# A change to a kernel

A Trainium2 kernel in Tile for eight cores. Each change is traced through the code before it is run; then its result is given, and at the end why.

## The inputs

From the reference program:

~~~python
D_MODEL = 1024
BATCH = 1
SEQ = 256
DEPTH = 2
GRID_W = 64
CTX_LEN = 256
HEAD_DIM = 64
N_HEADS_A = 8
N_KV_A = 2
N_HEADS_B = 8
N_KV_B = 2
BRANCH_WIDTH = 512
CONV_K = 3
WINDOW = 128
Q_BLOCK = 128
N_BRANCH = 3
N_EXPERTS = 16
EXPERT_HIDDEN = 1024
CAPACITY_FACTOR = 2
ROPE_BASE = 10000.0
EPS = 1e-6
NEG_INF = -1e30
KV_A = N_KV_A * HEAD_DIM
KV_B = N_KV_B * HEAD_DIM
KV_END = 2 * KV_A + 2 * KV_B
OFF_QA = KV_END
OFF_QB = OFF_QA + N_HEADS_A * HEAD_DIM
OFF_CONV = OFF_QB + N_HEADS_B * HEAD_DIM
OFF_GATE = OFF_CONV + 3 * BRANCH_WIDTH
PROJ_WIDTH = OFF_GATE + N_BRANCH * D_MODEL
kernel_name = "hybrid_parallel_gqa_window_shortconv_ecmoe_dit"
_drawn_inputs = setup_float32
def setup_float32(seed: int = 0) -> dict:
    key = jax.random.key(0)
    ks = jax.random.split(key, 22)
    D = D_MODEL
    def nrm(k, shape, scale):
        return jax.random.normal(k, shape, jnp.float32) * scale
    return {
        "x": nrm(ks[0], (BATCH, SEQ, D), 1.0),
        "c": nrm(ks[1], (BATCH, D), 1.0),
        "ctx": nrm(ks[2], (BATCH, CTX_LEN, D), 1.0),
        "c_ctx": nrm(ks[3], (D,), 1.0),
        "w_ada": nrm(ks[4], (DEPTH, D, 6 * D), 0.5 * D ** -0.5),
        "b_ada": nrm(ks[5], (DEPTH, 6 * D), 0.02),
        "g_mix": 1.0 + nrm(ks[6], (DEPTH, D), 0.02),
        "g_ffn": 1.0 + nrm(ks[7], (DEPTH, D), 0.02),
        "w_in": nrm(ks[8], (DEPTH, D, PROJ_WIDTH), D ** -0.5),
        "qg_a": 1.0 + nrm(ks[9], (DEPTH, HEAD_DIM), 0.02),
        "kg_a": 1.0 + nrm(ks[10], (DEPTH, HEAD_DIM), 0.02),
        "qg_b": 1.0 + nrm(ks[11], (DEPTH, HEAD_DIM), 0.02),
        "kg_b": 1.0 + nrm(ks[12], (DEPTH, HEAD_DIM), 0.02),
        "sink_b": nrm(ks[13], (DEPTH, N_HEADS_B), 0.5),
        "conv_w": nrm(ks[14], (DEPTH, CONV_K, BRANCH_WIDTH), CONV_K ** -0.5),
        "w_branch": nrm(ks[15], (DEPTH, N_BRANCH, BRANCH_WIDTH, D), BRANCH_WIDTH ** -0.5),
        "w_out": nrm(ks[16], (DEPTH, D, D), D ** -0.5),
        "w_router": nrm(ks[17], (DEPTH, D, N_EXPERTS), D ** -0.5),
        "w_e_gate": nrm(ks[18], (DEPTH, N_EXPERTS, D, EXPERT_HIDDEN), D ** -0.5),
        "w_e_up": nrm(ks[19], (DEPTH, N_EXPERTS, D, EXPERT_HIDDEN), D ** -0.5),
        "w_e_down": nrm(ks[20], (DEPTH, N_EXPERTS, EXPERT_HIDDEN, D), EXPERT_HIDDEN ** -0.5),
    }
def setup_float32(seed=0):
    import zlib
    import numpy as np
    out = dict(_drawn_inputs(seed))
    spreads = {}
    factors = {'ctx': 2.706,
     'g_mix': 4.532,
     'g_ffn': 6.314,
     'qg_a': 22.165,
     'kg_a': 23.655,
     'qg_b': 27.698,
     'kg_b': 31.77,
     'sink_b': 8.0}
    for name, (base, spread) in spreads.items():
        noise = np.random.default_rng([zlib.crc32(name.encode()), seed]).standard_normal(out[name].shape)
        drawn = base * np.exp(spread * noise) if base else spread * noise
        out[name] = __import__('jax').numpy.asarray(drawn.astype(out[name].dtype))
    for name, factor in factors.items():
        out[name] = (out[name] * factor).astype(out[name].dtype)
    return out
def setup_inputs():
    return {k: jnp.asarray(v).astype(jnp.bfloat16) for k, v in setup_float32(0).items()}
~~~

## The kernel

This version passes the check below. Parts that the changes do not touch are left out, as marked.

~~~python
import ml_dtypes
import numpy as np
import concourse.bass as bass
from concourse import mybir
BF = mybir.dt.bfloat16
F16 = mybir.dt.float16
F32 = mybir.dt.float32
ALU = mybir.AluOpType
ACT = mybir.ActivationFunctionType
AX = mybir.AxisListType
EIGHT = ("core_a", "core_b", "hbm")
EPS = 1e-6
# ... lines 13 to 18 left out
R1 = 22.0
# ... lines 20 to 37 left out
def _tables():
    t = {}
    eye = np.eye(128, dtype=np.float32)
    blk = np.zeros((128, 128), np.float32)
# ... lines 42 to 79 left out
def kernel(tc, ins, outs):
    nc = tc.nc
    V, S, G, PE, SY = nc.vector, nc.scalar, nc.gpsimd, nc.tensor, nc.sync
# ... lines 83 to 85 left out
    ET = mybir.EngineType
    with (
        tc.sbuf_pool(name="per", bufs=1) as per,
        tc.sbuf_pool(name="wx", bufs=NSLOT) as wxp,
# ... lines 90 to 96 stand in the diff
        def lbank(shape, dt=F32):
            return pp.tile(shape, dt, name="lo", tag="lo", bufs=2)
        def P(shape, dt, name):
# ... lines 100 to 102 left out
        hold = []
        bulk = []
        def release(us, after=None):
            if after is not None:
                hold.append(after)
            while bulk and us > 0:
                cost, fn = bulk.pop(0)
                fn()
                us -= cost
        def later(out, in_, cost):
            bulk.append((cost, lambda: wdma(out, in_, cost)))
        def wdma(out, in_, cost=0.79):
# ... lines 115 to 121 left out
            paced.append((i, cost))
            while hold:
                tc.add_manual_dep(i.ins, hold.pop().ins.name, DEP, reason="hold")
            return i
        cT = P([128, 2], BF, "cT")
        S.dma_start(out=cT[:, 0:1], in_=ins["c"].rearrange("a d -> d a"))
        SY.dma_start(out=cT[:, 1:2], in_=ins["c_ctx"][:].unsqueeze(1))
        identb = P([128, 128], BF, "identb")
        S.dma_start(out=identb[:], in_=T["idb"][:, :])
# ... lines 131 to 137 stand in the diff
        xin = wk.tile([128, 4, 128], BF, name="xin", tag="mg")
        SY.dma_start(out=xin[:, 0:2, :], in_=ins["x"][0].rearrange("(i p) d -> p i d", p=128))
        SY.dma_start(out=xin[:, 2:4, :], in_=ins["ctx"][0].rearrange("(i p) d -> p i d", p=128))
        SY.dma_start(out=wa[0][0][:, 0:2048], in_=ins["w_ada"][0][:, 0:2048])
        mask = P([128, 2, 256], BF, "mask")
        gml = P([128, 2, 2], BF, "gml")
        SY.dma_start(out=gml[:, :, 0], in_=ins["g_mix"].rearrange("l d -> d l"))
        bad = P([128, 12], BF, "bad")
        SY.dma_start(out=bad[:], in_=ins["b_ada"].rearrange("l (v s d) -> s d (l v)", v=6, s=8)[bass.ds(pid, 1)].squeeze(0))
        w_in = ins["w_in"]
        def alloc_mixer(l):
            w = {}
            w["q"] = wwp.tile([128, 8, 128], BF, name="wq")
            w["k"] = wwp.tile([128, 8, 64], BF, name="wkk")
            w["v"] = wwp.tile([128, 8, 64], BF, name="wv")
            w["cv"] = wwp.tile([128, 3, 8, 64], BF, name="wcv")
            w["g"] = wwp.tile([128, 3, 8, 128], BF, name="wg")
            w["b"] = wwp.tile([128, 2, 4, 128], BF, name="wb")
            w["c"] = wwp.tile([128, 8, 128], BF, name="wc")
            w["o"] = wwp.tile([128, 8, 128], BF, name="wo")
            return w
        def mixer_qkv(l, w, f):
            wl = w_in[l].rearrange("(k p) f -> p k f", p=128)
            kc = (pid // 4) * 256 + ((pid // 2) % 2) * 64
            f(w["q"][:], wl[:, :, bass.ds(512 + pid * 128, 128)], 1.46)
            f(w["k"][:], wl[:, :, bass.ds(kc, 64)], 0.73)
            f(w["v"][:], wl[:, :, bass.ds(kc + 128, 64)], 0.73)
        def mixer_rest(l, w):
            wl = w_in[l].rearrange("(k p) f -> p k f", p=128)
            for j in (1, 2, 0):
                later(w["cv"][:, j], wl[:, :, bass.ds(1536 + 512 * j + pid * 64, 64)], 0.73)
            for j in (2, 0, 1):
                later(w["g"][:, j], wl[:, :, bass.ds(3072 + 1024 * j + pid * 128, 128)], 1.46)
            wb = ins["w_branch"][l]
            for hf in range(2):
                later(w["c"][hf * 64:(hf + 1) * 64], wb[2].rearrange("(R p) f -> p R f", p=64)[:, :, bass.ds(pid * 128, 128)], 0.73)
            for j in range(2):
                later(w["b"][:, j], wb[j].rearrange("(R p) f -> p R f", p=128)[:, :, bass.ds(pid * 128, 128)], 0.73)
            later(w["o"][:], ins["w_out"][l].rearrange("(R p) f -> p R f", p=128)[:, :, bass.ds(pid * 128, 128)], 1.46)
# ... lines 177 to 179 left out
        ident16, blk, rot_f, cos_t, sin_t = t16[:, 0:128], t16[:, 128:256], t16[:, 256:384], t16[:, 384:640], t16[:, 640:896]
        pc = P([128, 387], F32, "pc")
        core, jcol, ident32 = pc[:, 0:2], pc[:, 2:3], pc[:, 259:387]
        own = [pc[0:32, 3:131], pc[0:16, 131:259]]
# ... lines 184 to 186 left out
        sel = [selt[:, 0:8], selt[0:16, 8:16]]
# ... lines 188 to 196 left out
        def late_loads():
            G.dma_start(out=mask[:], in_=T["maskb"][bass.ds(pidg // 4, 1)].squeeze(0).rearrange("p (a b) -> p a b", a=2))
            G.dma_start(out=sinkr[:], in_=ins["sink_b"].rearrange("l (g h) -> g l h", h=2)[bass.ds(pidg % 4, 1)].broadcast_to([128, 2, 2]))
            for hf in range(2):
                G.dma_start(out=cvw[hf * 64:(hf + 1) * 64], in_=ins["conv_w"].rearrange("l j d -> d l j"))
            G.dma_start(out=gml[:, :, 1], in_=ins["g_ffn"].rearrange("l d -> d l"))
            G.dma_start(out=wr[:], in_=ins["w_router"].rearrange("l d e -> d l e"))
# ... lines 204 to 209 stand in the diff
                    later(wa[l][i][:, o:o + 1024], ins["w_ada"][l][:, c0 + h * 1024:c0 + (h + 1) * 1024], 0.78)
        onesb = P([128, 1], BF, "onesb")
        G.memset(onesb[:], 1.0)
# ... lines 213 to 231 left out
        lall = [r8(lbuf, 100), r8(lbuf, 50)]
        x2all = [xbuf[:], r8(xbuf[:].rearrange("p R f -> p (R f)"), 256)]
        fall = mbuf[:, 0:4].rearrange("p R f -> p (R f)").bitcast(BF).rearrange("p (i R d) -> p i R d", i=2, R=8)
        shared = [mA, mB[0], mB[1], shr, shr2, ss8, xbuf, obuf, cbuf, mbuf]
        with tc.collective(replica_groups=[list(range(8))], shared_outs=[b[:] for b in shared], sems=NSEM) as cc:
            sems = iter(cc.sems)
            def xchg(dst, src, **kw):
                s = next(sems)
                cc.remote_dma_broadcast_einops(dst, src, remote_sem=s, **kw)
                cc.wait_inc(s, 16, acquire=[dst])
# ... lines 242 to 244 left out
            xres = P([128, 512], F32, "xres")
# ... lines 246 to 255 left out
            def send_ss2(a, b_, sq):
                n = b_ - a
                bs = bank([128, 512])
# ... lines 259 to 291 left out
            def mk_rstd(rstd, a, b_):
                br = bank([128, 512])
                PE.matmul(br[:, 0:b_ - a], ones8[:], ss8[:, a:b_], start=True, stop=True)
                S.activation(rstd[:, a:b_], br[:, 0:b_ - a], ACT.Ln, bias=eps[:])
                S.activation(rstd[:, a:b_], rstd[:, a:b_], ACT.Exp, scale=-0.5)
# ... lines 297 to 309 left out
            own16 = P([32, 2, 128], F16, "own16")
# ... lines 311 to 348 left out
            def ada_units(l):
                m0, n = ((16, 32), (0, 48))[l]
                pB = wk.tile([128, 48, 4], F32, name="pB", tag="rq", bufs=2)
                b = lbank([128, 48, 4])
                for m in range(n):
                    PE.matmul(b[:, m, :], wac(l, m0 + m), s4[:], start=True, stop=True)
                    if m == n - 1:
                        V.tensor_copy(pB[:, 0:n, :], b[:, 0:n, :])
                        xchg(mB[l][:], pB[:, 0:n].rearrange("p (v s) c -> p v s c", s=8), rearrange="R p v S c -> S p R v c")
                    if m % 8 == 7:
                        yield
            shp = P([128, 2, 3], F32, "shp")
            def ada_fold(l):
                if l == 0:
                    fold(mod[:, 2:6, :], mB[0], 4, 2)
                    V.tensor_copy(shp[:, :, 0], mod[:, 3, :])
                    xchg(shr[:, :, :, 0], shp[:, :, 0], repeat="R p c -> S p R c")
                else:
                    fold(mod[:, 6:12, :], mB[1], 6, 6)
                    V.tensor_copy(shp[:, :, 1], mod[:, 6, :])
                    V.tensor_copy(shp[:, :, 2], mod[:, 9, :])
                    xchg(shr2[:], shp[:, :, 1:3], repeat="R p c i -> S p R c i")
                    mkgain(g1, 1, 0)
                V.tensor_scalar(out=gt1h[:, l, :], in0=mod[:, l * 6 + 2, :], scalar1=0.5, scalar2=None, op0=ALU.mult)
                mkgain(g2, l, 1)
            def warm(n, after=None):
                b = lbank([128, 512])
                for _ in range(n):
                    i = PE.matmul(b[:], ident16, t16[:, 0:512], start=True, stop=True)
                    if after is not None:
                        tc.add_manual_dep(i.ins, after.ins.name, DEP, reason="warm")
                        after = None
            wex = {}
            order = [(nm, e, h) for e in range(2) for nm in ("w_e_gate", "w_e_up") for h in range(2)]
# ... lines 383 to 387 left out
                        wex[key] = wxp.tile([128, 4, 1024], BF, name="wx", tag="wx")
                    wdma(wex[key][:, f % 4, :], src[:, f, :])
                bulk.append((0.79, go))
            def load_experts(l, items):
                for nm, e, h in items:
                    for g in range(4):
                        load_chunk(l, nm, e, h * 4 + g)
            DOWN = [[(e, f) for f in range(8) for e in range(2)],
                    [(e, h * 4 + f) for f in range(4) for h in range(2) for e in range(2)]]
            def load_down(l, items):
                for e, f in items:
                    load_chunk(l, "w_e_down", e, f)
            load_experts(0, order)
            release(R0, xgi)
            def prologue(w):
                sh16 = wk.tile([128, 8, 2], F16, name="sh16", tag="sh16")
                V.tensor_copy(sh16[:], shr2[:, :, :, 0])
                bb = lbank([128, 16])
                for k in range(8):
                    PE.matmul(bb[:, 0:2], w["q"][:, k, :], sh16[:, k, :], start=(k == 0), stop=(k == 7))
                for k in range(8):
                    for h in range(2):
                        PE.matmul(bb[h * 64:(h + 1) * 64, 2:4], w["k"][:, k, :], sh16[:, k, :], start=(k == 0), stop=(k == 7))
                pb = wk.tile([128, 4], F32, name="pb", tag="pb")
# ... lines 412 to 424 stand in the diff
                parts = [(0, 256, 0), (256, 512, 1)] if l == 0 else [(0, 128, 0), (128, 256, 0)]
                xa = xbuf
# ... lines 427 to 433 stand in the diff
                    pbc = wk.tile([128, 4], F32, name="pbc", tag="pbc")
                    pbg = wk.tile([128, 6], F32, name="pbg", tag="pbg")
                    def conv_bias():
                        bb = lbank([128, 16])
                        for j in range(3):
                            for k in range(8):
                                PE.matmul(bb[0:64, j:1 + j], w["cv"][:, j, k, :], sh16[:, k, 0:1], start=(k == 0), stop=(k == 7))
                        V.tensor_copy(pbc[0:64, 0:3], bb[0:64, 0:3])
                    def gate_bias(j):
                        bb = lbank([128, 16])
                        for k in range(8):
                            PE.matmul(bb[:, 0:2], w["g"][:, j, k, :], sh16[:, k, :], start=(k == 0), stop=(k == 7))
                        V.tensor_scalar(out=pbg[:, 2 * j:2 * j + 2], in0=bb[:, 0:2], scalar1=0.5, scalar2=None, op0=ALU.mult)
# ... lines 447 to 452 stand in the diff
                    def __init__(u, qi, st):
                        u.qi, u.st, u.sl = qi, st, slice(st * 256, (st + 1) * 256)
                    def proj(u):
                        u.ps = bank([128, 512])
                        for k in range(8):
                            if u.qi == 0:
                                PE.matmul(u.ps[:, 0:256], w["q"][:, k, :], xa[:, k, u.sl], start=(k == 0), stop=(k == 7))
                            else:
                                for h in range(2):
# ... lines 462 to 468 stand in the diff
                        else:
                            S.activation(sq[:], u.ps[:, 0:256], ACT.Square, scale=1.0 / 16)
                        u.sq = sq
                    def blk(u):
                        u.p2 = bank([128, 512])
                        PE.matmul(u.p2[:, 0:256], blk, u.sq[:], start=True, stop=True)
                    def norm(u):
                        c = 2 * u.qi + u.st
                        rq = wk.tile([128, 256], F32, name="rq", tag="rq", bufs=2)
                        S.activation(rq[:], u.p2[:, 0:256], ACT.Ln, bias=eps[:])
                        S.activation(rq[:], rq[:], ACT.Exp, scale=-0.5)
                        o = qo if u.qi == 0 else ko
                        qn = wk.tile([128, 256], F16, name="qn", tag="qn", bufs=2)
                        if deferred:
                            V.scalar_tensor_tensor(out=qn[:], in0=u.t[:], scalar=pb[:, c:c + 1], in1=rq[:], op0=ALU.add, op1=ALU.mult)
                        else:
                            V.tensor_tensor(out=qn[:], in0=u.ps[:, 0:256], in1=rq[:], op=ALU.mult)
                        u.o, u.qn = o, qn
                    def fin(u):
                        o, qn = u.o, u.qn
                        if u.st == 0:
                            PE.matmul(u.p2[:, 256:512], rotg[:, u.qi, l, :], qn[:], start=True, stop=True)
                            a = wk.tile([128, 256], F16, name="ra", tag="ra", bufs=2)
                            V.tensor_tensor(out=a[:], in0=qn[:], in1=cosg[:, u.qi, l, :], op=ALU.mult)
                            b2 = wk.tile([128, 256], F16, name="rb", tag="rb", bufs=2)
                            V.tensor_tensor(out=b2[:], in0=u.p2[:, 256:512], in1=sin_t, op=ALU.mult)
                            V.tensor_tensor(out=o[:, u.sl], in0=a[:], in1=b2[:], op=ALU.add)
                        else:
                            V.tensor_scalar(out=o[:, u.sl], in0=qn[:], scalar1=gsel[:, u.qi, l:l + 1], scalar2=None, op0=ALU.mult)
                us = [QK(0, 0), QK(1, 0), QK(1, 1)] + ([QK(0, 1)] if ns == 2 else [])
                pv = bank([128, 4, 64])
                v = wk.tile([128, 4, 64], F16, name="v", tag="v")
                def vproj(tts):
# ... lines 502 to 513 stand in the diff
                    ps = lbank([128, 512])
                    for k in range(8):
                        for st in range(ns):
                            PE.matmul(ps[st * 64:(st + 1) * 64, 0:256], w["cv"][:, j, k, :], xa[:, k, st * 256:(st + 1) * 256], start=(k == 0), stop=(k == 7))
                    t = wk.tile([128, 256], F32, name="cvt%d" % j, tag="cvt%d" % j)
                    if deferred:
                        V.tensor_tensor(out=t[0:np_], in0=ps[0:np_, 0:256], in1=rstd[0:np_, 0:256], op=ALU.mult)
                        if j != 2:
                            V.tensor_scalar(out=t[0:np_], in0=t[0:np_], scalar1=pbc[0:np_, j:1 + j], scalar2=None, op0=ALU.add)
                    else:
                        V.tensor_copy(t[0:np_], ps[0:np_, 0:256])
                    cvt[j] = t
                us[0].proj()
# ... lines 527 to 555 stand in the diff
                G.memset(u[:, 257:258], 0.0)
# ... lines 557 to 568 stand in the diff
                    xchg(cbuf[:], pay[:], repeat="R p f -> S p R f")
                nq = 2 * ns
                at = [dict() for _ in range(nq)]
                osb = wk.tile([128, 512], F16, name="osb", tag="osb")
                def stA(qt):
                    d = at[qt]
                    k0 = 0 if qt < 2 else 2
                    nk = 4 - k0
                    d["k0"], d["nk"] = k0, nk
                    d["mx"] = wk.tile([128, 2], F32, name="mx", tag="mx", bufs=4)
# ... lines 579 to 587 left out
                def stB(qt):
                    d = at[qt]
                    nk = d["nk"]
# ... lines 591 to 596 left out
                    for h in range(2):
                        p = wk.tile([128, 512], F16, name="p", tag="p", bufs=3)
                        S.activation(p[:, 0:nk * 128], d["s"][h][:, 0:nk * 128], ACT.Exp, scale=0.125, bias=ng[:, h:h + 1], accum_out=z[:, h:h + 1])
                        d["p"].append(p)
# ... lines 601 to 603 left out
                def stC(qt):
                    d = at[qt]
                    nk = d["nk"]
                    pT = bank([128, 2, 4, 128], F16)
                    d["pt"] = wk.tile([128, 2, 4, 128], F16, name="ptS", tag="ptS", bufs=2)
                    for h in range(2):
# ... lines 610 to 617 stand in the diff
                    V.reciprocal(z[:], z[:])
                    pob = bank([128, 512])
                    po = pob[:, 0:128].rearrange("p (h d) -> p h d", h=2)
                    oT = pob[:, 128:192].bitcast(F16)
                    for h in range(2):
                        for k in range(d["nk"]):
# ... lines 624 to 629 stand in the diff
                    for a, b_, st in parts:
                        if b_ == e:
                            xchg(obuf[:, :, a:b_], osb[:, a:b_], repeat="R p f -> S p R f")
                            release(rel.pop(0), oi)
                gts = [None] * 3
                gps = {}
                def gate_units(j):
                    if deferred:
                        gate_bias(j)
                    ps = lbank([128, 512])
# ... lines 640 to 669 left out
                def fill(n):
                    for _ in range(n):
                        if next(filler, filler) is filler:
                            break
                def gate_act(j):
                    g = wk.tile([128, 512], F16, name="gt%d" % j, tag="gt%d" % j)
                    if deferred:
                        S.activation(g[:, 0:nt], gps[j][:, 0:nt], ACT.Tanh, scale=0.5, bias=pbg[:, 2 * j:2 * j + 1])
                    else:
                        S.activation(g[:, 0:nt], gps[j][:, 0:nt], ACT.Tanh, scale=0.5)
                    gts[j] = g
                stA(0)
# ... lines 682 to 724 stand in the diff
                mg = wk.tile([128, 512], F16, name="mg", tag="mg")
                for a, b_, st in parts:
                    n = b_ - a
                    pss = []
                    for j in range(2):
                        ps = bank([128, 512])
                        for R in range(4):
                            PE.matmul(ps[:, 0:n], w["b"][:, j, R, :], obuf[:, 4 * j + R, a:b_], start=(R == 0), stop=(R == 3))
                        pss.append(ps)
                    t0 = wk.tile([128, 256], F32, name="brt0", tag="brt0")
                    V.scalar_tensor_tensor(out=t0[:, 0:n], in0=gts[0][:, a:b_], scalar=1.0, in1=pss[0][:, 0:n], op0=ALU.add, op1=ALU.mult)
                    V.tensor_tensor(out=t2[:, a:b_], in0=t0[:, 0:n], in1=t2[:, a:b_], op=ALU.add)
                    t1 = wk.tile([128, 256], F32, name="brt1", tag="brt1")
                    V.scalar_tensor_tensor(out=t1[:, 0:n], in0=gts[1][:, a:b_], scalar=1.0, in1=pss[1][:, 0:n], op0=ALU.add, op1=ALU.mult)
# ... lines 739 to 746 stand in the diff
                bl = bank([128, 128])
                xg = wk.tile([128, 512], F16, name="xg2", tag="qk")
                sq = wk.tile([128, 512], BF, name="sq2", tag="cvt0")
                bT = bank([128, 4, 128], F16)
                x2p = wk.tile([128, 512], F16, name="x2p", tag="qq")
                lp = wk.tile([128, 100], F32, name="lp", tag="lp")
                sh2b = wk.tile([128, 2], F16, name="sh2b", tag="sh2b", bufs=1)
                V.tensor_copy(sh2b[:], mod[:, l * 6 + 3, :])
                for st in range(ns):
                    o0 = ntt * 17 + st * 16
                    PE.matmul(bl[:, o0:o0 + 16], sh2b[:, st:st + 1].broadcast_to([128, 128]), wr[:, l, :], start=True, stop=True)
                for a, b_, st in parts:
# ... lines 759 to 763 left out
                    S.activation(sq[:, a:b_], xres[:, a:b_], ACT.Square)
                    for tt in range(a // 128, b_ // 128):
                        ts = slice(tt * 128, (tt + 1) * 128)
                        PE.matmul(bl[:, tt * 16:(tt + 1) * 16], xg[:, ts], wr[:, l, :], start=True, stop=True)
                        PE.matmul(bl[:, ntt * 16 + tt:ntt * 16 + tt + 1], sq[:, ts], onesb[:], start=True, stop=True)
                V.tensor_copy(lp[:, 0:npay], bl[:, 0:npay])
                xchg(lall[l], lp[:, 0:npay], repeat="R p f -> S p R f")
                for tt in range(ntt):
                    PE.transpose(bT[:, tt, :], xg[:, tt * 128:(tt + 1) * 128], ident16)
                x2i = S.copy(x2p[:, 0:nt], bT[:, 0:ntt, :].rearrange("p a b -> p (a b)"))
# ... lines 774 to 784 stand in the diff
                af = wk.tile([128, 2, ns, 16], F32, name="af", tag="af")
                l_in = lg[:, 0:ntt * 16].rearrange("p (s i e) -> p i s e", s=ns, i=2)
                r_in = rst[:, 0:ntt].rearrange("p (s i) -> p i s", s=ns).unsqueeze(3).broadcast_to([128, 2, ns, 16])
                b_in = lg[:, ntt * 17:npay].rearrange("p (s e) -> p s e", s=ns).unsqueeze(1).broadcast_to([128, 2, ns, 16])
                V.tensor_tensor(out=af[:], in0=l_in, in1=r_in, op=ALU.mult)
                V.tensor_tensor(out=af[:], in0=af[:], in1=b_in, op=ALU.add)
                am = wk.tile([128, 2, ns], F32, name="am", tag="am")
                V.tensor_reduce(out=am[:], in_=af[:], axis=AX.X, op=ALU.max)
                V.tensor_tensor(out=af[:], in0=af[:], in1=am[:].unsqueeze(3).broadcast_to([128, 2, ns, 16]), op=ALU.subtract)
# ... lines 794 to 798 left out
                nr = 16 * ns
# ... lines 800 to 802 left out
                aT = wk.tile([128, 256], F32, name="aT", tag="u")
# ... lines 804 to 817 left out
                pm = wk.tile([32, 256], F16, name="pm", tag="pm")
# ... lines 819 to 830 left out
                for hb in range(2):
                    bg = bank([128, 4, rows])
                    for bi in range(4):
                        for st in range(ns):
                            for i in range(2):
                                tt = st * 2 + i
                                PE.matmul(bg[:, bi, st * 64:(st + 1) * 64], x2all[l][:, hb * 4 + bi, tt * 128:(tt + 1) * 128], sg[:, i, st * 64:(st + 1) * 64],
                                          start=(i == 0), stop=(i == 1))
                    s2 = (shr[:, hb * 4:(hb + 1) * 4, 0:ns, 0] if l == 0 else shr2[:, hb * 4:(hb + 1) * 4, 0:ns, 1]).unsqueeze(3).broadcast_to([128, 4, ns, 64])
                    V.tensor_tensor(out=xs[:, hb * 4:(hb + 1) * 4, 0:rows].rearrange("p b (s j) -> p b s j", s=ns),
                                    in0=bg[:].rearrange("p b (s j) -> p b s j", s=ns), in1=s2, op=ALU.add)
                nj = 32 * ns
                aus = []
                def half(t, hf):
                    if ns == 2:
                        return t[:, hf * 4:hf * 4 + 4, :]
# ... lines 847 to 852 stand in the diff
                        for k in range(8):
                            PE.matmul(o.rearrange("p (s j) -> p s j", s=ns), wex[nm, l, e, k // 4][:, k % 4, f * 128:(f + 1) * 128], rhs(k), start=(k == 0), stop=(k == 7))
                    pg = bank([128, 8, nj])
                    for f in range(8):
                        mm(pg[:, f, :], "w_e_gate", f)
                    th = wk.tile([128, 8, nj], F16, name="th", tag="ptS", bufs=2)
                    S.activation(th[:], pg[:], ACT.Tanh, scale=0.5)
                    h1 = wk.tile([128, 8, nj], F32, name="h1", tag="f32a", bufs=2)
# ... lines 861 to 870 stand in the diff
                            fs = range(hf * 4, hf * 4 + 4) if ns == 2 else (hf * 2, hf * 2 + 1, hf * 2 + 4, hf * 2 + 5)
                            for n_, f in enumerate(fs):
# ... lines 873 to 908 stand in the diff
                    for e in range(2):
                        for st in range(2):
                            r0 = st * 64 + e * 32
                            if ns == 2:
                                ff, lo, last = f, st * 32, f == 7
                            else:
                                ff, lo, last = st * 4 + f, 0, f == 3
# ... lines 916 to 918 left out
                V.tensor_scalar(out=y[:, 512:1024], in0=pd[1][:], scalar1=gate[:], scalar2=None, op0=ALU.mult)
                yi = S.activation(y[:, 0:512], pd[0][:], ACT.Copy, scale=gate[:])
# ... lines 921 to 929 stand in the diff
                    a0 = a - st * 256
                    ps = bank([128, 512])
                    hs = slice(st * 64, (st + 1) * 64) if ns == 2 else slice(0, 128)
# ... lines 933 to 938 stand in the diff
                        sq = wk.tile([128, 256], BF, name="sq", tag="sq1", bufs=2)
# ... lines 940 to 958 stand in the diff
        for i in range(2):
            SY.dma_start(out=outs[0][0, i * 128:(i + 1) * 128, :], in_=fall[:, i].rearrange("p R d -> p (R d)"))
~~~

## The check

Each version is built for the chip and then run in the instruction-level simulator with its race detector on. The run must end, and the outputs must be finite and agree with the reference within bounds. A version can fail by a data race, a semaphore race, a deadlock, NaN or inf, wrong values, a read of memory that it has not written, or a refusal by the build. The simulator fills memory that was never written with NaN and refuses most reads of bytes that still belong to an earlier tile. Tile gives a tile its slot at its first write; tiles of one tag take their slots in the order in which the code first writes them, while other ready work may be reordered; a deadlock over slots is found when the kernel is built. The race detector takes semaphore waits and drains, with what follows from them, as order. Queue order serves between TensorE's matmuls and transposes, except in the row-tile case below; on another engine it does not order a compute instruction's write after an earlier compute instruction's read, whatever the distance. It also counts as data races, when nothing orders them, two engines on one PSUM bank and 32-partition quadrant, reads included; two matmuls from different row tiles of one tiling mode into one bank and quadrant; and two Pool instructions in which different Q7 cores both read or both write the same 16 partitions, the cores being counted from each operand's start partition. A wait on an engine's compute instruction covers its earlier compute instructions. Most reads of SBUF or PSUM bytes last written under another tensor's name are refused, padding included.

## Change 1, to the kernel above

~~~diff
--- before.py
+++ after.py
@@ -90,7 +90,7 @@
         tc.sbuf_pool(name="ww", bufs=1) as wwp,
         tc.sbuf_pool(name="wk", bufs=1) as wk,
         tc.psum_pool(name="ps", bufs=1) as pp,
-        tc.manual_schedule(engines={ET.Activation, ET.SP, ET.PE}),
+        tc.manual_schedule(engines={ET.Activation, ET.SP, ET.PE, ET.DVE}),
     ):
         def bank(shape, dt=F32):
             return pp.tile(shape, dt, name="bk", tag="bk", bufs=6)
@@ -131,7 +131,7 @@
         identb = identb[:]
         S.preload_act_table_set("exp_and_others")
         wa = []
-        for l in range(2):
+        for l in range(1):
             wa.append([wxp.tile([128, 4096], BF, name="wa", tag="wx"), wxp.tile([128, 4096], BF, name="wa", tag="wx")])
         def wac(l, m):
             return wa[l][m // 32][:, (m % 32) * 128:(m % 32 + 1) * 128]
@@ -204,6 +204,8 @@
             G.dma_start(out=selt[:], in_=T["sel"][:, :, :])
         gain_loads()
         def load_ada(l):
+            if l == 1:
+                wa.append([wxp.tile([128, 4096], BF, name="wa", tag="wx"), wxp.tile([128, 4096], BF, name="wa", tag="wx")])
             for i, c0 in ((0, 0), (0, 2048), (1, 4096))[1 - l:]:
                 for h in range(2):
                     o = c0 % 4096 + h * 1024
@@ -412,13 +414,7 @@
                 pbs = wk.tile([128, 4], F32, name="pbs", tag="pbs")
                 V.tensor_copy(pb[:], bb[:, 0:4])
                 V.tensor_scalar(out=pbs[:], in0=pb[:, 0:4], scalar1=1.0 / 16, scalar2=None, op0=ALU.mult)
-                bvp = lbank([128, 2, 64])
-                for st in range(2):
-                    for k in range(8):
-                        PE.matmul(bvp[:, st, :], sh16[:, k, st:st + 1].broadcast_to([128, 128]), w["v"][:, k, :], start=(k == 0), stop=(k == 7))
-                bv = wk.tile([128, 2, 64], F32, name="bv", tag="bv")
-                V.tensor_copy(bv[:], bvp[:])
-                return sh16, pb, pbs, bv
+                return sh16, pb, pbs
             def layer(l, w, pro=None):
                 ns = 2 if l == 0 else 1
                 nt = 256 * ns
@@ -427,7 +423,7 @@
                 deferred = l == 1
                 rel = list(RELEASE[l])
                 if deferred:
-                    sh16, pb, pbs, bv = pro
+                    sh16, pb, pbs = pro
                     rstd = wk.tile([128, 512], F32, name="rstd", tag="rstd")
                     rtok = wk.tile([128, 4], F32, name="rtok", tag="rtok")
                     rj = wk.tile([128, 128], F32, name="rj", tag="cpay")
@@ -447,6 +443,7 @@
                     def mk_rtok(tt):
                         V.scalar_tensor_tensor(out=rj[:], in0=rstd[:, tt * 128:(tt + 1) * 128], scalar=1.0, in1=ident32, op0=ALU.mult, op1=ALU.mult, accum_out=rtok[:, tt:tt + 1])
                     mk_rstd(rstd, 0, 256)
+                    mk_rstd(rstd, 256, 512)
                 qo = wk.tile([128, 512], F16, name="qq", tag="qq")
                 ko = wk.tile([128, 512], F16, name="qk", tag="qk")
                 class QK:
@@ -462,7 +459,7 @@
                                     u.last = PE.matmul(u.ps[h * 64:(h + 1) * 64, 0:256], w["k"][:, k, :], xa[:, k, u.sl], start=(k == 0), stop=(k == 7))
                         sq = wk.tile([128, 256], F16, name="qksq", tag="qksq", bufs=3)
                         if deferred:
-                            u.t = wk.tile([128, 256], F32, name="qkt", tag="qkt", bufs=2)
+                            u.t = wk.tile([128, 256], F32, name="qkt", tag="f32a" if u.qi and u.st else "qkt", bufs=2)
                             V.tensor_tensor(out=u.t[:], in0=u.ps[:, 0:256], in1=rstd[:, u.sl], op=ALU.mult)
                             c = 2 * u.qi + u.st
                             S.activation(sq[:], u.t[:], ACT.Square, scale=1.0 / 16, bias=pbs[:, c:c + 1])
@@ -502,12 +499,18 @@
                     for tt in tts:
                         for k in range(8):
                             PE.matmul(pv[:, tt, :], xa[:, k, tt * 128:(tt + 1) * 128], w["v"][:, k, :], start=(k == 0), stop=(k == 7))
-                    if deferred:
-                        for tt in tts:
-                            mk_rtok(tt)
-                            V.scalar_tensor_tensor(out=v[:, tt, :], in0=pv[:, tt, :], scalar=rtok[:, tt:tt + 1], in1=bv[:, tt // 2, :], op0=ALU.mult, op1=ALU.add)
-                    else:
+                    if not deferred:
                         V.tensor_copy(v[:, tts[0]:tts[-1] + 1, :], pv[:, tts[0]:tts[-1] + 1, :])
+                def vbias():
+                    bvp = lbank([128, 2, 64])
+                    for st in range(2):
+                        for k in range(8):
+                            PE.matmul(bvp[:, st, :], sh16[:, k, st:st + 1].broadcast_to([128, 128]), w["v"][:, k, :], start=(k == 0), stop=(k == 7))
+                    bv = wk.tile([128, 2, 64], F32, name="bv", tag="bv")
+                    V.tensor_copy(bv[:], bvp[:])
+                    for tt in range(4):
+                        mk_rtok(tt)
+                        V.scalar_tensor_tensor(out=v[:, tt, :], in0=pv[:, tt, :], scalar=rtok[:, tt:tt + 1], in1=bv[:, tt // 2, :], op0=ALU.mult, op1=ALU.add)
                 np_ = 64 * ns
                 cvt = {}
                 def conv_proj(j):
@@ -527,29 +530,30 @@
                 us[1].proj()
                 us[0].blk()
                 us[0].norm()
-                if deferred:
-                    mk_rstd(rstd, 256, 512)
                 us[2].proj()
                 us[1].blk()
                 us[1].norm()
                 if ns == 2:
                     us[3].proj()
                 us[0].fin()
-                us[1].fin()
-                us[2].blk()
-                us[2].norm()
-                vproj((0, 1))
-                if ns == 2:
+                if deferred:
+                    vproj((0, 1))
+                    us[2].blk()
+                    us[2].norm()
+                    us[1].fin()
+                    vproj((2, 3))
+                else:
+                    us[1].fin()
+                    us[2].blk()
+                    us[2].norm()
+                    vproj((0, 1))
                     us[3].blk()
                     us[3].norm()
-                vproj((2, 3))
+                    vproj((2, 3))
                 S.preload_act_table_set("exp_and_others")
-                if deferred:
-                    conv_bias()
                 us[2].fin()
                 if ns == 2:
                     us[3].fin()
-                conv_proj(1)
                 u = wk.tile([128, 258], F32, name="u", tag="u")
                 pay = wk.tile([128, 256], F16, name="cpay", tag="cpay", bufs=1)
                 G.memset(u[:, 0:1], 0.0)
@@ -557,12 +561,13 @@
                 if ns == 1:
                     G.memset(pay[64:128, :], 0.0)
                 cv = wk.tile([128, 256], F32, name="cv", tag="cv", bufs=1)
-                def conv_rest():
+                def conv_rest1():
                     if deferred:
                         V.scalar_tensor_tensor(out=u[0:np_, 1:257], in0=cvt[2][0:np_], scalar=pbc[0:np_, 2:3], in1=cvt[1][0:np_], op0=ALU.add, op1=ALU.mult)
                     else:
                         G.tensor_tensor(out=u[0:np_, 1:257], in0=cvt[2][0:np_], in1=cvt[1][0:np_], op=ALU.mult)
                     G.tensor_scalar(out=cv[0:np_], in0=u[0:np_, 0:256], scalar1=cvf[0:np_, l, 0:1], scalar2=None, op0=ALU.mult)
+                def conv_rest2():
                     V.scalar_tensor_tensor(out=cv[0:np_], in0=u[0:np_, 1:257], scalar=cvf[0:np_, l, 1:2], in1=cv[0:np_], op0=ALU.mult, op1=ALU.add)
                     V.scalar_tensor_tensor(out=cv[0:np_], in0=u[0:np_, 2:258], scalar=cvf[0:np_, l, 2:3], in1=cv[0:np_], op0=ALU.mult, op1=ALU.add)
                     G.tensor_tensor(out=pay[0:np_], in0=cvt[0][0:np_], in1=cv[0:np_], op=ALU.mult)
@@ -610,8 +615,8 @@
                         for k in range(nk):
                             PE.transpose(pT[:, h, k, :], d["p"][h][:, k * 128:(k + 1) * 128], ident16)
                     for h in range(2):
-                        (S.copy if (h == 0 or qt >= 2) else V.tensor_copy)(d["pt"][:, h, 0:nk, :], pT[:, h, 0:nk, :])
-                def stD(qt):
+                        (S.copy if ((h == 0 and (ns == 2 or qt == 1)) or qt >= 2) else V.tensor_copy)(d["pt"][:, h, 0:nk, :], pT[:, h, 0:nk, :])
+                def stD1(qt):
                     d = at[qt]
                     z = d["z"]
                     V.tensor_tensor(out=z[:], in0=z[:], in1=d["es"][:], op=ALU.add)
@@ -624,6 +629,9 @@
                             PE.matmul(po[:, h, :], d["pt"][:, h, k, :], v[:, d["k0"] + k, :], start=(k == 0), stop=(k == d["nk"] - 1))
                     ot = wk.tile([128, 2, 64], F16, name="ot", tag="ot", bufs=2)
                     V.tensor_tensor(out=ot[:], in0=po, in1=z[:].unsqueeze(2).broadcast_to([128, 2, 64]), op=ALU.mult)
+                    d["ot"], d["oT"] = ot, oT
+                def stD2(qt):
+                    ot, oT = at[qt]["ot"], at[qt]["oT"]
                     PE.transpose(oT, ot[:].rearrange("p h d -> p (h d)"), ident16)
                     oi = V.tensor_copy(osb[:, qt * 128:(qt + 1) * 128], oT)
                     e = (qt + 1) * 128
@@ -682,43 +690,61 @@
                 stB(0)
                 stA(1)
                 stB(1)
-                conv_proj(2)
-                conv_proj(0)
-                fill(8)
-                conv_rest()
-                stC(0)
-                gate_act(2)
                 if nq > 2:
+                    conv_proj(1)
+                    conv_proj(2)
+                    conv_rest1()
+                    conv_proj(0)
+                    fill(8)
+                    stC(0)
+                    gate_act(2)
                     fill(2)
                     stA(2)
+                    conv_rest2()
                     fill(2)
                     stB(2)
-                    stD(0)
-                    fill(4)
+                    stD1(0)
+                    fill(2)
                     stC(1)
+                    stD2(0)
+                    fill(2)
                     stA(3)
+                    gate_act(0)
+                    stB(3)
+                    stD1(1)
+                    fill(3)
+                    stC(2)
+                    stD2(1)
+                    fill(5)
+                    gate_act(1)
+                    stD1(2)
+                    fill(3)
+                    stC(3)
+                    stD2(2)
+                    fill(2)
+                    stD1(3)
+                    fill(2)
+                    stD2(3)
+                else:
+                    vbias()
+                    conv_bias()
+                    conv_proj(1)
+                    stC(0)
+                    conv_proj(2)
+                    conv_rest1()
+                    stD1(0)
+                    stC(1)
+                    conv_proj(0)
+                    stD2(0)
+                    fill(8)
+                    conv_rest2()
+                    stD1(1)
+                    gate_act(2)
+                    fill(5)
+                    stD2(1)
                     fill(3)
                     gate_act(0)
-                    stB(3)
-                    stD(1)
-                    fill(3)
-                    stC(2)
-                    fill(3)
-                    gate_act(1)
-                    stD(2)
-                    fill(3)
-                    stC(3)
-                    fill(3)
-                    stD(3)
-                else:
-                    fill(4)
-                    stD(0)
-                    fill(2)
-                    stC(1)
-                    fill(4)
-                    gate_act(0)
-                    stD(1)
-                    fill(6)
+                    fill(8)
                     gate_act(1)
                 fill(99)
                 S.preload_act_table_set(LNEXP)
@@ -739,8 +765,8 @@
                     mgi = V.tensor_tensor(out=mg[:, a:b_], in0=t1[:, 0:n], in1=t2[:, a:b_], op=ALU.add)
                     xchg(mbuf[:, :, a:b_], mg[:, a:b_], repeat="R p f -> S p R f")
                     release(rel.pop(0), mgi)
-                if l == 0:
-                    ada_fold(0)
+                    if l == 0 and st == 0:
+                        ada_fold(0)
                 warm(2)
                 ntt = 2 * ns
                 npay = ntt * 17 + ns * 16
@@ -774,11 +800,12 @@
                 xchg(x2all[l], x2p[:, 0:nt], repeat="R p f -> S p R f")
                 hold.append(x2i)
                 if l == 0:
-                    load_ada(1)
-                    load_down(0, DOWN[0][:8])
+                    load_down(0, DOWN[0])
                 release(1e9)
                 lg = wk.tile([128, 100], F32, name="lg", tag="lg")
-                V.tensor_reduce(out=lg[:, 0:npay], in_=lall[l].rearrange("p R f -> p f R"), axis=AX.X, op=ALU.add)
+                lsrc = lall[l].rearrange("p R f -> p f R")
+                V.tensor_reduce(out=lg[:, ntt * 16:npay], in_=lsrc[:, ntt * 16:npay], axis=AX.X, op=ALU.add)
+                V.tensor_reduce(out=lg[:, 0:ntt * 16], in_=lsrc[:, 0:ntt * 16], axis=AX.X, op=ALU.add)
                 rst = wk.tile([128, 4], F32, name="rst", tag="rst")
                 S.activation(rst[:, 0:ntt], lg[:, ntt * 16:ntt * 17], ACT.Ln, scale=1.0 / 1024, bias=eps[:])
                 S.activation(rst[:, 0:ntt], rst[:, 0:ntt], ACT.Exp, scale=-0.5)
@@ -847,6 +874,24 @@
                     return t.rearrange("p (s f) j -> p s f j", s=2)[:, :, hf * 2:hf * 2 + 2, :]
                 def whole(t):
                     return t if ns == 2 else t.rearrange("p (s f) j -> p s f j", s=2)
+                sgt = []
+                gate = wk.tile([128, 1], F32, name="gate", tag="gate")
+                def own_gate():
+                    bga = bank([128, 256])
+                    PE.matmul(bga[:], own[l], aT[0:nr], start=True, stop=True)
+                    bow = lbank([128, 256])
+                    PE.matmul(bow[:], own16[0:nr, l, :], pm[0:nr], start=True, stop=True)
+                    oh = wk.tile([128, 256], F16, name="oh", tag="ra", bufs=2)
+                    V.tensor_scalar(out=oh[:], in0=bow[:], scalar1=jcol, scalar2=None, op0=ALU.is_equal)
+                    gj = wk.tile([128, 256], F32, name="gj", tag="cv")
+                    V.scalar_tensor_tensor(out=gj[:], in0=oh[:], scalar=0.5, in1=bga[:], op0=ALU.mult, op1=ALU.mult, accum_out=gate[:])
+                def scatter(c2):
+                    bs = lbank([128, 2, 256])
+                    for c in range(2):
+                        PE.matmul(bs[:, c, :], sel[l][:, c2 * 2 + c, :], pm[0:nr], start=True, stop=True)
+                    sgc = wk.tile([128, 2, 256], F16, name="sgt", tag=("brt0", "brt1", "mg", "osb")[c2])
+                    V.tensor_scalar(out=sgc[:], in0=bs[:], scalar1=jcol, scalar2=None, op0=ALU.is_equal)
+                    sgt.append(sgc)
                 for e in range(2):
                     rhs = lambda k: xs[:, k, 0:rows].rearrange("p (s e j) -> p s e j", s=ns, e=2)[:, :, e, :]
                     def mm(o, nm, f):
@@ -861,10 +906,16 @@
                     V.scalar_tensor_tensor(out=h1[:], in0=th[:], scalar=1.0, in1=pg[:], op0=ALU.add, op1=ALU.mult)
                     au = wk.tile([128, 8, nj], BF, name="au", tag="gt%d" % e)
                     if e == 0:
+                        own_gate()
+                        scatter(0)
                         pu = bank([128, 8, nj])
                         for f in range(8):
                             mm(pu[:, f, :], "w_e_up", f)
+                            if f == 3:
+                                scatter(1)
                         V.tensor_tensor(out=au[:], in0=h1[:], in1=pu[:], op=ALU.mult)
+                        scatter(2)
+                        scatter(3)
                     else:
                         for hf in range(2):
                             pu = bank([128, 4, nj])
@@ -873,36 +924,6 @@
                                 mm(pu[:, n_, :], "w_e_up", f)
                             V.tensor_tensor(out=half(au[:], hf), in0=half(h1[:], hf), in1=whole(pu[:]), op=ALU.mult)
                     aus.append(au)
-                    if e == 0 and l == 0:
-                        for _ in ada_units(1):
-                            pass
-                        load_down(0, DOWN[0][8:])
-                        release(1e9)
-                        nw = alloc_mixer(1)
-                        mixer_qkv(1, nw, wdma)
-                        mixer_rest(1, nw)
-                        release(2.1)
-                if l == 0:
-                    ada_fold(1)
-                bga = bank([128, 256])
-                PE.matmul(bga[:], own[l], aT[0:nr], start=True, stop=True)
-                bow = lbank([128, 256])
-                PE.matmul(bow[:], own16[0:nr, l, :], pm[0:nr], start=True, stop=True)
-                oh = wk.tile([128, 256], F16, name="oh", tag="ra", bufs=2)
-                V.tensor_scalar(out=oh[:], in0=bow[:], scalar1=jcol, scalar2=None, op0=ALU.is_equal)
-                gj = wk.tile([128, 256], F32, name="gj", tag="cv")
-                gate = wk.tile([128, 1], F32, name="gate", tag="gate")
-                V.scalar_tensor_tensor(out=gj[:], in0=oh[:], scalar=0.5, in1=bga[:], op0=ALU.mult, op1=ALU.mult, accum_out=gate[:])
-                sgt = []
-                def scatter(c2):
-                    bs = lbank([128, 2, 256])
-                    for c in range(2):
-                        PE.matmul(bs[:, c, :], sel[l][:, c2 * 2 + c, :], pm[0:nr], start=True, stop=True)
-                    sgc = wk.tile([128, 2, 256], F16, name="sgt", tag=("brt0", "brt1", "mg", "osb")[c2])
-                    V.tensor_scalar(out=sgc[:], in0=bs[:], scalar1=jcol, scalar2=None, op0=ALU.is_equal)
-                    sgt.append(sgc)
-                for c2 in range(4):
-                    scatter(c2)
                 y = wk.tile([128, 1024], F16, name="y", tag="f32a", bufs=2)
                 pd = [bank([128, 512]) for _ in range(2)]
                 for f in range(8 // (3 - ns)):
@@ -921,9 +942,15 @@
                 S.preload_act_table_set(LNEXP)
                 xchg(ybuf[:], y[:], rearrange="R p (S f) -> S p R f")
                 if l == 0:
-                    release(3.0, yi)
-                    npro = prologue(nw)
-                warm(2)
+                    hold.append(yi)
+                    load_ada(1)
+                    nw = alloc_mixer(1)
+                    mixer_rest(1, nw)
+                    release(4.7)
+                    mixer_qkv(1, nw, wdma)
+                    release(2.1)
+                    for _ in ada_units(1):
+                        pass
                 pcs = []
                 for a, b_, st in parts:
                     n = b_ - a
@@ -933,6 +960,9 @@
                     for c in range(8):
                         PE.matmul(ps[:, 0:n], ybuf[hs, c, :], sgt[c // 2][hs, c % 2, a0:a0 + n], start=(c == 0), stop=(c == 7))
                     pcs.append(ps)
+                if l == 0:
+                    warm(4)
+                    ada_fold(1)
                 for ci, (a, b_, st) in enumerate(parts):
                     V.scalar_tensor_tensor(out=xres[:, a:b_], in0=pcs[ci][:, 0:b_ - a], scalar=mod[:, l * 6 + 5, st:st + 1], in1=xres[:, a:b_], op0=ALU.mult, op1=ALU.add)
                     if l == 0:
@@ -940,19 +970,19 @@
                         S.activation(sq[:], xres[:, a:b_], ACT.Square)
                         send_x(1, a, b_)
                         si_ = send_ss2(a, b_, sq)
-                        if ci == 1:
-                            load_experts(1, order)
-                            load_down(1, DOWN[1])
-                            release(R1, si_)
-                    else:
-                        bf_ = bank([128, 128])
-                        PE.transpose(bf_[:], xres[:, a:b_], ident32)
-                        fp = wk.tile([128, 128], BF, name="fp", tag="fp", bufs=2)
-                        V.tensor_copy(fp[:], bf_[:])
-                        xchg(fall[:, ci], fp[:], repeat="R p d -> S p R d")
                 if l == 0:
-                    warm(3)
+                    load_experts(1, order)
+                    load_down(1, DOWN[1])
+                    release(R1, si_)
+                    npro = prologue(nw)
+                    warm(4)
                     return nw, npro
+                for ci, (a, b_, st) in enumerate(parts):
+                    bf_ = bank([128, 128])
+                    PE.transpose(bf_[:], xres[:, a:b_], ident32)
+                    fp = wk.tile([128, 128], BF, name="fp", tag="fp", bufs=2)
+                    (V.tensor_copy if ci == 0 else S.copy)(fp[:], bf_[:])
+                    xchg(fall[:, ci], fp[:], repeat="R p d -> S p R d")
             warm(6, g1i)
             nw, npro = layer(0, W)
             layer(1, nw, pro=npro)
~~~

### Trace

1. Hunks, in order.
 - Pools: DVE joins `manual_schedule`, so Vector instructions keep code order.
 - `wa`: only layer 0's pair is made at the start. `load_ada(1)` makes the second pair (tag `wx`).
 - `prologue`: `bvp`/`bv` leave it, and the tuple shrinks to three, unpacked as three.
 - Layer 1 top: `mk_rstd(rstd, 256, 512)` moves up.
 - `QK.proj`: the third `qkt` tile takes tag `f32a`.
 - `vproj`: the deferred evacuation, `mk_rtok` included, moves into new `vbias()` (lbank, tags `bv`, `cpay`).
 - QK sequence: reordered for layer 1. `conv_bias` and `conv_proj(1)` move later.
 - `conv_rest` is split in two, and `stD` is split in two (`pob` lives longer).
 - Copy engine of `stC` changes; attention schedules and `fill` counts are rewritten.
 - `ada_fold(0)` moves inside the parts loop, at `st == 0`.
 - MoE: all 16 down chunks load early; the `lg` reduction is split; `own_gate` and `scatter` move into expert 0.
 - Layer tail: `load_ada(1)`, `alloc_mixer(1)`, loads, `ada_units(1)`, `ada_fold(1)` and `prologue` move after the experts. The `fall` output loop is separated, and its second copy goes to ScalarE.

2. Late `wa[1]`. Is `wa[1]` appended before use? `load_ada(1)` appends before its `later(wa[l][i]...)` calls, and `ada_units(1)` follows it. Are its DMAs traced before the matmuls read? Bulk was emptied by `release(1e9)`. The calls are 3 x 2 at 0.78, in total 4.68. `release(4.7)` still has 0.02 left after six pops and takes a seventh, `cv[1]`. All six loads are issued before `for _ in ada_units(1)`.

3. `wx` slots. Before, eight expert tiles, two `wa` tiles and two down tiles (8 chunks) preceded expert 0: 12. Now eight plus four down tiles: 12. NSLOT is on a left-out line. The two `wa` tiles now come after the gate and up matmuls in PE order, so their slots can be freed by earlier instructions.

4. Mixer weights. `alloc_mixer(1)` reuses single-slot `ww` tags after layer 0's last reads of them. After `cv[1]`, `release(2.1)` issues `cv[2]`, `cv[0]`, `g[2]` (0.73 + 0.73 leaves 0.64, so one more). The remaining 7.3 goes in `release(R1, si_)` with R1 = 22, before layer 1 is traced. Every weight has its writer ahead of its reader.

5. Early `mk_rstd(256, 512)` takes one more bank and reads `ss8`, filled by `send_ss2` in layer 0's tail. `rstd` columns 256 to 511 are written before `us[2].proj()` reads `u.sl` = 256:512. That read is closed.

6. `f32a` for `QK(1, 1)`: 256 fp32 is 1 KiB, against `y` at 2 KiB in two slots. The latest earlier holders are layer 0's `h1` and `y`, whose last readers precede in code. It frees at `norm` before layer 1's `h1`.

7. PSUM banks in layer 1. `pv` now stays live until `vbias`. After its first write come `us[2].p2` and, if each head's scores take a bank (the lines are left out), four banks for `stA(0)` and `stA(1)`: six in all. The next is `stC(0)`'s `pT`, and `vbias` stands before it. The longer `pob` in `stD1`/`stD2` has at most a `pT` and a couple of other banks between. In `stD2` the PE transpose into `oT` reads `ot`, which depends on the Vector read of `po` in the same bank, so those two accesses are ordered.

8. `fill` counts. Layer 1 reached `gate_act(1)` after 24 units before, and `gate_act(2)` after 8, consistent with 8 units per gate. Now layer 1 has 8, 5 + 3 and 8; layer 0 has 8, then 2 + 2 + 2 + 2, then 3 + 5. Each `gate_act` lands on a gate boundary. The generator's body is left out.

9. Tag `p` has 3 slots, and `stB(0)`, `stB(1)` write four. The fourth Exp on ScalarE waits for `stC(0)`'s first transposes. Does PE reach `stC(0)` without that Exp? It needs Vector evacuations of lbanks, such as `V.tensor_copy(t[0:np_], ...)` in layer 0 and `bv` in layer 1, which depend on PE. The lines after the Exp inside `stB` are left out; on the printed lines that waiting does not close a circle.

10. `vbias` writes, name by name. `bv` is written by `V.tensor_copy(bv[:], bvp[:])` before its reader. `rtok` is written by `accum_out`. The discarded main output is `rj`, made by `rj = wk.tile([128, 128], F32, name="rj", tag="cpay")`. Pool `wk` has `bufs=1`. The other `cpay` tile is `pay = wk.tile([128, 256], F16, name="cpay", tag="cpay", bufs=1)`. Both have 512 bytes per partition, and they share one slot. Which is written first in layer 1?

11. Before the change, `vproj((0, 1))` and `vproj((2, 3))` called `mk_rtok` 0 to 3, all ahead of `pay`'s allocation. `rj` took the slot first, its last access was `mk_rtok(3)`, and `pay` took the slot afterwards.

12. After the change, layer 1 (`ns == 1`) runs in this code order:
 - `vproj((0, 1))`, `vproj((2, 3))`: matmuls only, no `rj` write.
 - `us[2].fin()`, then `pay` is made and `G.memset(pay[64:128, :], 0.0)` writes it: the first `cpay` write of layer 1.
 - `stA(0)`, `stB(0)`, `stA(1)`, `stB(1)`.
 - `vbias()`: `mk_rtok(0)` writes `rj`: the second `cpay` tile.
 - `conv_rest1()`, then `conv_rest2()` with `G.tensor_tensor(out=pay[0:np_], ...)` and `xchg(cbuf[:], pay[:], ...)`: the last accesses of `pay`.
 A slot belongs to a tile from its first write, and tiles of one tag are first written in code order. So `pay` owns the slot, although the `tile()` call for `rj` came earlier.

13. Can `pay` be released before `mk_rtok(0)`? Its release needs the exchange, which needs the Pool product, which reads `cv` from the two `V.scalar_tensor_tensor(out=cv...)` of `conv_rest2`. Those are Vector instructions behind `mk_rtok(0)` in code, and DVE is now in `manual_schedule`, so they cannot move ahead. `mk_rtok(0)` waits for `pay`'s release; that release waits for Vector work behind `mk_rtok(0)`. The circle is closed on every schedule. Could Pool's freedom delay the memset behind `mk_rtok`? Pool is not in the set, but code order of first writes in a tag still puts `pay` first.

14. Layer 0 does not meet it: it has no `rj`, and `vbias` is called only in the `else` branch of `nq > 2`.

15. Remaining places. `own_gate` and `scatter` read `aT` and `pm`, both made earlier; lbanks `bow`, `bs0`, `bs1` rotate over two slots and each is read by a Vector line before reuse. `scatter(1)` between `pu` columns uses another bank and leaves `pu`'s groups whole. The two `lg` reductions together cover 0 to `npay`. `ada_fold(0)` at `st == 0` writes `mod` and `gt1h` ahead of the residual. `S.copy` from PSUM to SBUF for `fp` is legal.

16. Weighing. The single `cpay` slot, with `pay` written first and `rj` needed before `pay`'s last use, is certain and does not depend on timing. It is met when the kernel is built, ahead of any simulated race or value. The forecast is a deadlock over the slot.

Verdict before the run: it deadlocks (chance of passing: 4 in 100).

### Result

The version deadlocked.

~~~text
concourse.bass_interp.DeadlockException: Deadlock detected!
Tile rj_1620 (needed by I-1822, InstTensorScalarPtr from kernel.py::444) is waiting for a slot of tag 'cpay' of pool 'wk' (bufs=1); all of that tag's slots are held by cpay_1758.
Tile lo_1880 (needed by I-1881, InstMatmult from kernel.py::520) is waiting for a slot of tag 'lo' (without tag= or offset=, a tile's tag is its name) of pool 'ps' (bufs=2); all of that tag's slots are held by lo_1830, lo_1856.
If the tiles on a line above must be live at the same time, raise bufs= for their tag or give some of them another tag.
Core 0, ins I-1823, InstTensorScalarPtr from kernel.py::513 deadlocked waiting for instruction I-1822, InstTensorScalarPtr from kernel.py::444 to complete in instruction I-1823
Core 0, ins I-1824, InstTensorScalarPtr from kernel.py::444 deadlocked waiting for instruction I-1822, InstTensorScalarPtr from kernel.py::444 to complete in instruction I-1824
Core 0, ins I-1824, InstTensorScalarPtr from kernel.py::444 deadlocked waiting for instruction I-1823, InstTensorScalarPtr from kernel.py::513 to start in instruction I-1824
Core 0, ins I-1825, InstTensorScalarPtr from kernel.py::513 deadlocked waiting for instruction I-1824, InstTensorScalarPtr from kernel.py::444 to complete in instruction I-1825
Core 0, ins I-1825, InstTensorScalarPtr from kernel.py::513 deadlocked waiting for instruction I-1823, InstTensorScalarPtr from kernel.py::513 to start in instruction I-1825
Core 0, ins I-1826, InstTensorScalarPtr from kernel.py::444 deadlocked waiting for instruction I-1824, InstTensorScalarPtr from kernel.py::444 to complete in instruction I-1826
Core 0, ins I-1826, InstTensorScalarPtr from kernel.py::444 deadlocked waiting for instruction I-1825, InstTensorScalarPtr from kernel.py::513 to start in instruction I-1826
Core 0, ins I-1827, InstTensorScalarPtr from kernel.py::513 deadlocked waiting for instruction I-1823, InstTensorScalarPtr from kernel.py::513 to start in instruction I-1827
[cut]
~~~

## Trying a fix

Steps 10 to 13 found it: I-1822 is `mk_rtok(0)`, rj_1620 its `rj`, and cpay_1758 is `pay`. The lo_1880 line follows from it: both held lbanks await Vector reads behind I-1822. `rj` needs another slot; tag `ra` has 512 bytes and is idle there. The message is cut.

~~~diff
--- before.py
+++ after.py
@@ -427,5 +427,5 @@
                     rstd = wk.tile([128, 512], F32, name="rstd", tag="rstd")
                     rtok = wk.tile([128, 4], F32, name="rtok", tag="rtok")
-                    rj = wk.tile([128, 128], F32, name="rj", tag="cpay")
+                    rj = wk.tile([128, 128], F32, name="rj", tag="ra", bufs=2)
                     pbc = wk.tile([128, 4], F32, name="pbc", tag="pbc")
                     pbg = wk.tile([128, 6], F32, name="pbg", tag="pbg")
~~~

`rj` now follows the two `ra` tiles of `us[0].fin()` and `us[1].fin()`, whose Vector reads stand earlier in code, and precedes `oh`, which is written after `mk_rtok(3)`. Both shapes take 512 bytes, so the space total stays. `pay` keeps `cpay` alone. The lbanks then drain. The remaining risk is a later slot circle, race or shortage that the deadlock hid, above all in the reordered layer tail and attention; the printed lines show none. Chance of passing: 76 in 100.

The patched version passed the check.

The run confirms that moving `rj` to the two `ra` slots opens the circle, and that no second fault stops the check; the patched version was not run on a chip. For the check the patch cures the fault. It gives up no part of the change: `vbias()`, the rewritten schedules and `ET.DVE` stay. Its one cost is that `rj` now shares the two `ra` slots with the `a` tiles of `fin` and with `oh`.

## Why change 1 failed

The deciding rule comes from the check's description: a tile takes its slot at its first write, and the first writes of one tag keep code order, wherever the `tile()` calls stand. Before the change, `mk_rtok` ran inside `vproj`, ahead of the memset of `pay`, so `rj` had the slot first and was done with it before `pay` was written.

On a chip. The build stops while the instructions are being ordered, so no program exists and nothing reaches a chip.

The trace in hindsight. Steps 10 to 13 decided it, and they hold: one slot, `pay` written first, and the release of `pay` behind `mk_rtok(0)` on Vector. Step 1 is wrong in one detail: it lists `ada_fold(1)` and `prologue` among what moves after the experts, but both already stood behind the expert loop and only move further back. Recounted: both tiles are 512 bytes; `release(4.7)` takes six loads of 0.78 and then `cv[1]`; the remaining mixer cost is 7.3; the fills give 8, 8 and 8 in both layers. The message settles the doubt in step 13 over Pool's freedom, since it names `pay`'s tile as the holder. Steps 3, 7, 8 and 9 rested partly on left-out lines, and the patched version, which keeps those lines, bears out that none of them stops the kernel.

To carry over. When a change moves the first write or the last use of a tile, list the tag's tiles by first write, not by `tile()` call. Wherever all of the tag's slots are taken, check that the last use of the earlier tile that must free one does not depend on the later tile's first write, through data or through an engine that keeps code order. With one slot, the earlier tile is the one just before.
